# A change to a kernel

A Trainium2 kernel in raw Bass. Each change is traced through the code before it is run; then its result is given, and at the end why.

## The inputs

From the reference program:

~~~python
D_MODEL = 1024
BATCH = 1
SEQ = 256
DEPTH = 2
MLA_HEADS = 4
MLA_NOPE = 128
MLA_ROPE = 64
MLA_V = 128
MLA_Q_RANK = 384
MLA_KV_RANK = 256
ROPE_THETA = 10000.0
DIFF_HEADS = 4
DIFF_QK = 64
DIFF_V = 2 * DIFF_QK
MIX_WIDTH = MLA_HEADS * MLA_V + DIFF_HEADS * DIFF_V
IN_SIZES = (MLA_Q_RANK, MLA_KV_RANK, MLA_ROPE,
            DIFF_HEADS * 2 * DIFF_QK, DIFF_HEADS * 2 * DIFF_QK, DIFF_HEADS * DIFF_V)
IN_COLS = MLA_Q_RANK + MLA_KV_RANK + MLA_ROPE + 3 * DIFF_HEADS * 2 * DIFF_QK
NUM_BUCKETS = 32
MAX_DISTANCE = 128
D_FF_DENSE = 2816
N_EXPERTS = 8
TOP_K = 2
D_FF_EXPERT = 3584
N_DENSE = (DEPTH + 1) // 2
N_MOE = DEPTH // 2
DN_ALPHA = (2 * DEPTH) ** 0.25
DN_BETA = (8 * DEPTH) ** -0.25
BLOCK_Q = 128
PLE_DIM = 256
N_EVEN = (DEPTH + 1) // 2
N_ODD = DEPTH // 2
RG_WIDTH = 512
RG_BLOCKS = 8
RG_BLOCK = RG_WIDTH // RG_BLOCKS
RG_CONV = 4
RG_C = 8.0
ML_HEADS = 4
ML_HEAD_DIM = 128
ML_WIDTH = ML_HEADS * ML_HEAD_DIM
ML_CONV = 4
ML_CHUNK = 64
AT_HEADS = 16
def setup_inputs(seed=0):
    out = dict(first_inputs(seed))
    for name, value in second_inputs(seed + 1).items():
        if name != "x":
            out[name + "_2"] = value
    return out
def setup_inputs(seed=0):
    import zlib
    import numpy as np
    out = dict(_drawn_inputs(seed))
    spreads = {}
    factors = {'mla_q_norm': 8.0,
     'mla_kv_norm': 8.0,
     'diff_lambda': 2.745,
     'diff_norm': 6.262,
     'norm_ple_2': 5.795,
     'rg_b_a_2': 8.0,
     'rg_b_x_2': 8.0,
     'ml_conv_b_2': 7.6,
     'at_q_norm_2': 8.0,
     'at_k_norm_2': 8.0,
     'at_sinks_2': 52.279,
     'ff_conv_b_2': 4.494}
    for name, (base, spread) in spreads.items():
        noise = np.random.default_rng([zlib.crc32(name.encode()), seed]).standard_normal(out[name].shape)
        drawn = base * np.exp(spread * noise) if base else spread * noise
        out[name] = __import__('jax').numpy.asarray(drawn.astype(out[name].dtype))
    for name, factor in factors.items():
        out[name] = (out[name] * factor).astype(out[name].dtype)
    return out
~~~

## The kernel

This version passes the check below. Parts that the changes do not touch are left out, as marked.

~~~python
import math
from contextlib import ExitStack
import numpy as np
import concourse.bass as bass
from concourse import mybir
ALU = mybir.AluOpType
ACT = mybir.ActivationFunctionType
F = mybir.dt.float32
I32 = mybir.dt.int32
FR = mybir.dt.float32r
AX = mybir.AxisListType.X
MUL, ADD, SUB, MAX, MIN = ALU.mult, ALU.add, ALU.subtract, ALU.max, ALU.min
P = 128
CAP = 128
NP = 256 // CAP
NS = 3
NX = 4
# ... lines 18 to 31 left out
def offsets(table):
    at, out = 0, {}
    for name, n in table:
        out[name] = (at, n)
        at += n
    return out, at
# ... lines 38 to 88 left out
    def tick(self, *names):
        self.n += self.step
        self.name(*names)
        return self.sem, self.step
    def name(self, *names):
        if self.draft:
            self.known.update((x, self.n) for x in names)
    def of(self, name):
        return self.sem, (self.known.get(name, self.step) if self.draft else self.known[name])
    def last(self):
        return self.sem, self.n
class Stream:
    def __init__(self):
        self.loads, self.units, self.un, self.ld = [], [], {}, {}
        self.pos, self.held = 0, {}
    def add(self, name, src, shape, by="cols", ring=NS):
        self.pos %= ring
        m, slot = len(self.loads), self.pos
        self.loads.append((src, shape, by, slot, self.held.get(slot), len(self.units)))
# ... lines 108 to 110 left out
        self.un[name] = [len(self.units), len(self.units) + 1]
        self.units += [(m, 0), (m, 1)]
# ... lines 113 to 134 left out
def all_loads(d):
# ... lines 136 to 150 left out
    w.moe_end = len(w.loads), len(w.units)
# ... lines 152 to 179 left out
def again_loads(d):
    w = Stream()
    moe_loads(d, w)
    w.moe_end = len(w.loads), len(w.units)
    return w
def build(nc, d, out):
    known, draft = {}, bass.Bass()
    dd = {name: draft.dram_tensor(f"d_{name}", x.shape, x.dtype, kind="Internal").ap() for name, x in d.items()}
    for nc_, d_, out_ in ((draft, dd, draft.dram_tensor("d_out", out.shape, F, kind="Internal").ap()), (nc, d, out)):
        with ExitStack() as ctx:
            program(nc_, ctx, d_, out_, known, nc_ is draft)
class Side:
    def __init__(self, sig, tag, w, slots):
        self.pe, self.act, self.dve, self.pool = (sig(f"{x}_done{tag}") for x in ("pe", "act", "dve", "pool"))
        self.w_hi, self.w_lo = sig(f"w_hi{tag}"), sig(f"w_lo{tag}")
# ... lines 195 to 197 left out
def program(nc, ctx, d, out, known, draft):
    T, V, A, G, Y = nc.tensor, nc.vector, nc.scalar, nc.gpsimd, nc.sync
    def sb(name, shape, dt=F):
# ... lines 201 to 220 left out
    AR = sb("arena", [P, AREA])
# ... lines 222 to 225 left out
    XD = nc.dram_tensor("token_rows", (1536, 1024), F, kind="Internal").ap()
    YD = nc.dram_tensor("expert_rows", (896, 1024), F, kind="Internal").ap()
    PSM = ctx.enter_context(nc.psum_tensor("psum", [P, 8, 512], F))
    XX, YY, CK = (XH, XL), (YH, YL), (YH[:, 3:5, :], YL[:, 3:5, :])
# ... lines 230 to 232 left out
    main = Side(sig, "", all_loads(d), NS + NX)
    more = Side(sig, "_again", again_loads(d), NS + NX)
    pe, act, dve, pool = main.pe, main.act, main.dve, main.pool
    un = main.w.un
# ... lines 237 to 264 left out
    def claim_bank(b, but=()):
# ... lines 266 to 281 left out
    def hold_clock(b, n, first=None, second=None):
        ps, w, x = take(b), ones if first is None else first, C("ones") if second is None else second
        for _ in range(n):
            i = T.matmul(ps[:, 0:256], w, x, start=True, stop=True)
        name = ("held", b, pe.n)
        i.then_inc(*pe.tick(name))
        empties(b, (pe, name))
# ... lines 289 to 292 left out
    def raw_half(s, n):
        m, h = s.w.units[n]
# ... lines 295 to 299 left out
    def unit(s, n):
        m, _ = s.w.units[n]
        _, (a, b), by, _, _, _ = s.w.loads[m]
        a, b = (a, b // 2) if by == "cols" else (a // 2, b)
        return tuple(x[:, n % NU, 0:a * b].rearrange("p (a b) -> p a b", a=a) for x in (WH, WL))
    def load_to(s, m):
        while s.dma_at < m:
            i = s.dma_at
            src, _, by, q, before, u0 = s.w.loads[i]
            if before is not None:
                Y.wait_ge(*s.w_lo.of(s.w.loads[before][5] + 1))
# ... lines 311 to 314 left out
    def hi_to(s, n, end=None):
        while s.hi_at < min(n, len(s.w.units) if end is None else end):
            i = s.hi_at
            m, h = s.w.units[i]
            if h == 0:
                A.wait_ge(*s.landed[s.w.loads[m][3]].of(m))
            if i >= NU:
                A.wait_ge(*s.pe.of(("unit", i - NU)))
            A.activation(unit(s, i)[0], raw_half(s, i), ACT.Copy).then_inc(*s.w_hi.tick(i))
            s.hi_at += 1
    def lo_to(s, n, end=None):
        while s.lo_at < min(n, len(s.w.units) if end is None else end):
            i = s.lo_at
            hi, lo = unit(s, i)
            V.wait_ge(*s.w_hi.of(i))
            V.tensor_tensor(lo, raw_half(s, i), hi.bitcast(F), SUB).then_inc(*s.w_lo.tick(i))
            s.lo_at += 1
    def gemm_a(ps, s, n, c0, x, kn, xw=None):
        w = unit(s, n)
        T.wait_ge(*s.w_lo.of(n))
# ... lines 335 to 342 left out
    def step_b(ps, x, w, first, last):
        T.matmul(ps, x[0], w[0], start=first, stop=False)
        T.matmul(ps, x[0], w[1], start=False, stop=False)
        return T.matmul(ps, x[1], w[0], start=False, stop=last)
# ... lines 347 to 350 left out
    def at_t(x, k, t):
        return tuple(h[:, k, t * P:(t + 1) * P] for h in x)
    def act_x(st, c):
        A.activation(XH[:, 2 * c:2 * c + 2, :], XT[:, 2 * c:2 * c + 2, :], ACT.Copy).then_inc(*act.tick(f"{st}.xh{c}"))
    def dve_x(st, c):
        V.wait_ge(*act.of(f"{st}.xh{c}"))
        V.tensor_tensor(XL[:, 2 * c:2 * c + 2, :], XT[:, 2 * c:2 * c + 2, :], XH[:, 2 * c:2 * c + 2, :].bitcast(F),
                        SUB).then_inc(*dve.tick(f"{st}.x{c}"))
# ... lines 359 to 393 left out
    def dve_keep(st, ab, scale, bias):
# ... lines 395 to 401 left out
        for c in range(4):
            s = slice(2 * c, 2 * c + 2)
            V.wait_ge(*act.of(f"{st}.h1{c}"))
            V.tensor_tensor(XL[:, s, :], XT[:, s, :], XH[:, s, :].bitcast(F), SUB).then_inc(*dve.tick(f"{st}.x{c}"))
# ... lines 406 to 421 left out
    def pe_sums(name, i, groups, two):
        ps, hd = claim(i), 2 if two else 1
        w = len(groups) * hd
        for t in range(2):
            for n, chunks in enumerate(groups):
                for c, sq in enumerate(chunks):
# ... lines 428 to 431 left out
    def dve_scales(name, i, w, inv_n, eps, at=256):
        ps = pair(i)
        val, r, w1, w2 = (SC[:, o:o + 2 * w] for o in (at, at + 2 * w, at + 4 * w, at + 6 * w))
# ... lines 435 to 437 left out
        elif isinstance(inv_n, list):
            for n, (x, y) in enumerate(zip(inv_n, eps)):
# ... lines 440 to 446 left out
    def scales_at(w, at=256):
        return SC[:, at + 2 * w:at + 4 * w].rearrange("p (t n) -> p t n", t=2)
# ... lines 449 to 465 left out
        V.tensor_reduce(nm, L, AX, MAX, negate=True).then_inc(*dve.tick(f"{st}.m{u}"))
# ... lines 467 to 509 left out
    def dve_ln_z(st, Z, t):
        _, mv, y, _, _, _, _, _ = norm_tiles(t)
        V.tensor_scalar(half(Z, t, 0), half(Z, t, 0), mv[:, 0:1], y, SUB, MUL).then_inc(*dve.tick(f"{st}.z{t}0"))
# ... lines 513 to 515 left out
        A.activation(half(Z, t, 1), half(Z, t, 1), ACT.Identity, scale=y, bias=nb).then_inc(*act.tick(f"{st}.z{t}1"))
# ... lines 517 to 524 left out
        l, which = n // 2, n % 2 + 1
# ... lines 526 to 533 left out
        A.activation(half(Z, t, h), half(X, t, h), ACT.Square, scale=1.0 / 32, accum_out=ss[:, h:h + 1]
                     ).then_inc(*act.tick(f"{st}.sq{t}"))
# ... lines 536 to 557 left out
    def dve_rows(st, banks, t, b):
        V.wait_ge(*act.of(f"{st}.h{t}{b}"))
        s = slice(t * P, (t + 1) * P)
        V.tensor_tensor(XL[:, 4 * b:4 * b + 4, s], heads(bk(banks[t][b]), 4), XH[:, 4 * b:4 * b + 4, s].bitcast(F), SUB
# ... lines 562 to 565 left out
        A.activation(junk, half(X, t, b), ACT.Square, scale=1.0 / 32, accum_out=ss[:, b:b + 1]).then_inc(*act.tick(f"{st}.ms"))
# ... lines 567 to 639 left out
    def pe_project(st, pairs, x, ready, between, turn, order=range(8), early=False, blocks=False):
# ... lines 641 to 645 left out
        def step(n, t, h):
            u = us[n]
            return step_b(pp[t][:, h * 512:(h + 1) * 512], at_t(x(order[n]), order[n], t),
                          tuple(q[:, 0, h * 512:(h + 1) * 512] for q in unit(main, u)), n == 0, n == 7)
        if blocks:
            for t in range(2):
                claim(pairs[t])
                for n in range(4):
                    T.wait_ge(*main.w_lo.of(us[n]))
# ... lines 655 to 657 left out
                    if t:
                        i.then_inc(*pe.tick(("unit", us[n])))
        for n in range(4 if blocks else 0, 4):
            T.wait_ge(*main.w_lo.of(us[n]))
# ... lines 662 to 665 left out
            i.then_inc(*pe.tick(("unit", us[n])))
            if n in between:
                between[n]()
        for t in range(2):
            for h in range(2):
                for n in range(4, 8):
                    if (t, h) == (0, 0):
                        T.wait_ge(*main.w_lo.of(us[n]))
# ... lines 674 to 676 left out
                    names = [("unit", us[n])] if t and h else []
                    if n == 7:
                        names.append(f"{st}.r{t}{h}")
# ... lines 680 to 705 left out
    def pe_mixer(l):
# ... lines 707 to 712 left out
        def chunk(n, c, ps, xw=None):
            u = un[f"{st}.in{n}"][c]
            gemm_a(ps[:, c * 256:(c + 1) * 256], main, u, 0, XX, 8, xw).then_inc(*pe.tick(("unit", u), f"{st}.in{n}"))
# ... lines 716 to 737 left out
        if l == 0:
            T.wait_ge(*x_in.of("all"))
            hold_clock(7, 4, XT[:, 0, 0:P], XT[:, 1, :])
# ... lines 741 to 781 left out
        for n in range(2):
            for h, u in enumerate(un[f"{st}.dv{n}"]):
                w = unit(main, u)
                T.wait_ge(*main.w_lo.of(u))
                for k in range(2):
                    kk = 4 * n + 2 * h + k
                    for t in range(2):
                        x = step_b(pv[:, t * 512:(t + 1) * 512], at_t(XX, kk, t), tuple(q[:, k, :] for q in w), kk == 0, kk == 7)
                x.then_inc(*pe.tick(("unit", u), f"{st}.dv"))
                if (n, h) == (1, 0):
                    ps = take(1)
                    T.wait_ge(*act.of(f"{st}.sq2"))
                    for t in range(2):
                        for i, chunks in enumerate(((0, 1, 2), (3, 4))):
# ... lines 796 to 812 left out
        def up(i, ws):
            ps = claim(i)
            for m, u in enumerate(un[f"{st}.uq{ws}"]):
                for c in range(2):
                    x = gemm_a(ps[:, (2 * m + c) * 256:(2 * m + c + 1) * 256], main, u, c * P, YY, 3)
                x.then_inc(*pe.tick(("unit", u), f"{st}.uq{ws}"))
# ... lines 819 to 840 left out
        second = up(3, 1)
        av_diff(0)
        next(second)
        av_diff(1)
        next(second)
# ... lines 846 to 851 left out
        x.then_inc(*pe.tick(("unit", uk), f"{st}.uk"))
# ... lines 853 to 862 left out
        ps, w = claim(2), unit(main, uv)
        T.wait_ge(*main.w_lo.of(uv))
        for t in range(2):
            for k in range(2):
                x = step_b(ps[:, t * 512:(t + 1) * 512], at_t(CK, k, t), tuple(q[:, k, :] for q in w), k == 0, k == 1)
        x.then_inc(*pe.tick(("unit", uv), f"{st}.uv"))
# ... lines 869 to 908 left out
        def turn(t):
            pe_turn(f"{st}ln", ar(0, 2, 1024), (0, 3), t)
            if t == 0:
                hold_clock(7, (7, 5)[l])
# ... lines 913 to 919 left out
        if l == 0:
            hold_clock(2, 4)
    def act_mixer(l):
# ... lines 923 to 931 left out
        def latent(n, b):
# ... lines 933 to 937 left out
            for i, c in enumerate(cs):
# ... lines 939 to 1025 left out
    def dve_mixer(l, xr):
# ... lines 1027 to 1051 left out
        def latent(n, b):
            V.wait_ge(*act.of(f"{st}.yh{n}"))
            for i, c in enumerate((2 * n, 2 * n + 1) if n < 2 else (4,)):
                sc = S(f"qn{l}")[:, c:c + 1] if c < 3 else S(f"kvn{l}")[:, c - 3:c - 2]
                V.scalar_tensor_tensor(YL[:, c, :], bk(b)[:, i * 256:(i + 1) * 256], sc, YH[:, c, :].bitcast(F), MUL, SUB
# ... lines 1057 to 1067 left out
        V.tensor_tensor(LAM[:, 4:5], LAM[:, 3:4], LAM[:, 2:3], SUB).then_inc(*dve.tick())
# ... lines 1069 to 1097 left out
        for n, (x, y) in enumerate(((192.0 / 384, 192e-6), (1.0 / 256, 1e-6))):
# ... lines 1099 to 1116 left out
        def turned(t):
            V.wait_ge(*act.of(f"{st}.dh{t}"))
            V.scalar_tensor_tensor(XL[:, 4:8, t * P:(t + 1) * P], heads(bk(2 + t), 4), DNL,
                                   XH[:, 4:8, t * P:(t + 1) * P].bitcast(F), MUL, SUB).then_inc(*dve.tick(f"{st}.d{t}"))
# ... lines 1121 to 1150 left out
        def values(t, b):
            V.wait_ge(*act.of(f"{st}.ah{t}"))
            s = slice(t * P, (t + 1) * P)
            V.tensor_tensor(XL[:, 0:4, s], heads(bk(b), 4), XH[:, 0:4, s].bitcast(F), SUB).then_inc(*dve.tick(f"{st}.a{t}"))
# ... lines 1155 to 1169 left out
    def pe_ffn(st, nj, xw, gu, yp, tail, turn, between={}):
        def y(t, h):
            return pair(yp[t])[:, h * 512:(h + 1) * 512]
        def step(j, c, t, h):
            k = j % 2
            o = k * 512 + c * 256 + t * P
            return step_b(y(t, h), (YHf[:, o:o + P], YLf[:, o:o + P]),
                          tuple(q[:, 0, h * 512:(h + 1) * 512] for q in unit(main, un[f"{st}.d{j}"][c])),
                          j == 0 and c == 0, j == nj - 1 and c == 1)
        def down(j):
            T.wait_ge(*dve.of(f"{st}.hl{j}"))
            if j == 0:
                claim(yp[0])
                claim(yp[1])
            for c, u in enumerate(un[f"{st}.d{j}"]):
                T.wait_ge(*main.w_lo.of(u))
                for t in range(2):
                    for h in range(2):
                        i = step(j, c, t, h)
                i.then_inc(*pe.tick(("unit", u), f"{st}.down{j}"))
        for j in range(nj):
            ps = claim(gu[j % 2])
            for n, name in enumerate("gu"):
                for c, u in enumerate(un[f"{st}.{name}{j}"]):
                    i = gemm_a(ps[:, n * 512 + c * 256:n * 512 + (c + 1) * 256], main, u, 0, XX, 8,
                               xw if (j, n, c) == (0, 0, 0) else None)
                    i.then_inc(*pe.tick(("unit", u), f"{st}.{name}{j}"))
# ... lines 1197 to 1199 left out
            if 0 < j <= nj - tail:
                down(j - 1)
        last = [(j, c) for j in range(nj - tail, nj) for c in range(2)]
        for t in range(2):
            for h in range(2):
                for j, c in last:
                    u = un[f"{st}.d{j}"][c]
                    if (t, h) == (0, 0):
                        T.wait_ge(*main.w_lo.of(u))
                        T.wait_ge(*dve.of(f"{st}.hl{j}"))
                    i = step(j, c, t, h)
                    names = [("unit", u)] if t and h else []
                    if (j, c) == last[-1]:
                        names.append(f"{st}.y{t}{h}")
# ... lines 1214 to 1222 left out
    def act_hidden_hi(st, j):
        h, _, _, hh, _ = ffn_tiles(j)
        A.wait_ge(*dve.of(f"{st}.h{j}"))
        if j > 1:
            A.wait_ge(*pe.of(f"{st}.down{j - 2}"))
        A.activation(hh, h, ACT.Copy).then_inc(*act.tick(f"{st}.hh{j}"))
    def dve_hidden(st, j, gu):
# ... lines 1230 to 1237 left out
        V.tensor_tensor(hl, h, hh.bitcast(F), SUB).then_inc(*dve.tick(f"{st}.hl{j}"))
# ... lines 1239 to 1396 left out
    SE, GC8 = ar(4096, 2, CAP), ar(4352, 8)
    XE = [x.rearrange("p a b -> p (a b)")[:, 0:8 * CAP].rearrange("p (k c) -> p k c", k=8) for x in XX]
    YE = [x.rearrange("p a b -> p (a b)")[:, 1024:2048] for x in XX]
    ST = [x[:, 4, :] for x in YY]
    HH = [[x[:, k * 512:(k + 1) * 512] for x in (YHf, YLf)] for k in range(2)]
    GU = [[PSM[:, 2 * k + m, :] for m in range(2)] for k in range(2)]
    YB, TB, MB = [PSM[:, 4 + h, :] for h in range(2)], PSM[:, 6, :], PSM[:, 7, :]
# ... lines 1404 to 1408 left out
    def pe_router():
# ... lines 1410 to 1419 left out
        hold_clock(2 + 1, 4)
# ... lines 1421 to 1430 left out
        hold_clock(3, 3)
# ... lines 1432 to 1437 left out
    def dve_router():
# ... lines 1439 to 1461 left out
        V.tensor_tensor(RSM[:, 0:2], tv[:, :, 1], tv[:, :, 0], SUB).then_inc(*dve.tick("mo.df"))
# ... lines 1463 to 1465 left out
    def dve_gates():
# ... lines 1467 to 1483 left out
        V.tensor_scalar(RSM[:, 9:10], RSM[:, 8:9], float(CAP), None, ALU.is_gt).then_inc(*dve.tick())
        V.wait_ge(*dve.last())
        V.tensor_copy(FL[:, 1:2], RSM[:, 9:10]).then_inc(*dve.tick("mo.flag"))
    def dve_places():
        def each(x):
            return x.rearrange("p (r t e) -> p r t e", r=2, t=2)
        kept, at, both, row = EQ[:, 0:16], EQ[:, 16:32], EQ[:, 32:64], EQ[:, 64:96]
        back, in7, to, in8, spare = (EQ[:, 96 + 4 * n:100 + 4 * n] for n in range(5))
        te = "p (t e) -> p t e"
        V.tensor_scalar(kept, RPOS, float(CAP), None, ALU.is_lt).then_inc(*dve.tick())
        V.scalar_tensor_tensor(at.rearrange(te, t=2), C("iota")[:, 0:8].unsqueeze(1).to_broadcast([P, 2, 8]), 128.0,
# ... lines 1495 to 1501 left out
        for r in range(2):
            V.tensor_tensor(row[:, 16 * r:16 * r + 16], both[:, 16 * r:16 * r + 16], at, MUL).then_inc(*dve.tick())
# ... lines 1504 to 1513 left out
        V.tensor_tensor(to, to, in8, SUB).then_inc(*dve.tick())
# ... lines 1515 to 1543 left out
    def gather_bank(e, b):
        return YB[1] if (e, b) == (0, 1) else MB
    def scatter_bank(e, n):
        return bk(n) if e == 7 else MB
    def by_matrix(s, e):
        return s is more or e == 7
    def pe_experts(s):
# ... lines 1551 to 1559 left out
                T.transpose(MB[:, t * P:(t + 1) * P], SE[:, t, :], ident)
            for t in range(2):
                i = T.matmul(MB[:, 256:257], SE[:, t, :], RGATE[:, t * 8 + e:t * 8 + e + 1], start=t == 0, stop=t == 1)
            i.then_inc(*s.pe.tick(f"st{e}"))
            mb[:] = [(s.act, f"st{e}")]
        def gather(e, b):
            to = gather_bank(e, b)
            if to is MB:
                take_mb()
            if s is main and e:
                T.wait_ge(*rows_in.of(e))
                for k in range(4):
                    i = T.transpose(to[:, k * CAP:(k + 1) * CAP], XS[:, (4 * b + k) * P:(4 * b + k + 1) * P], ident)
            else:
                for k in range(4):
                    for t in range(2):
                        i = T.matmul(to[:, k * CAP:(k + 1) * CAP], X[:, t, (4 * b + k) * P:(4 * b + k + 1) * P], SE[:, t, :],
                                     start=t == 0, stop=t == 1)
            i.then_inc(*s.pe.tick(f"xe{e}.{b}"))
            if to is MB:
                mb[:] = [(s.dve, f"xe{e}.{b}")]
        def scatter(e, n):
            t, h = n // 2, n % 2
            to = scatter_bank(e, n)
            T.wait_ge(*s.dve.of(f"y{e}.{h}"))
            if e < 7:
                take_mb()
            for z in range(2):
                i = T.matmul(to, ST[e % 2][:, t * P:(t + 1) * P], YE[z][:, h * 512:(h + 1) * 512], start=z == 0, stop=z == 1)
            i.then_inc(*s.pe.tick(f"sc{e}.{n}"))
            if e < 7:
                mb[:] = [(s.dve, f"sc{e}.{n}")]
        def turn(e, j):
            k = (e + j) % 2
            T.wait_ge(*s.dve.of(f"h{e}.{j}"))
            if (e, j) != (0, 0):
                T.wait_ge(*s.dve.of(f"hl{e}.{j - 1}" if j else f"hl{e - 1}.6"))
            for c in range(4):
                i = T.transpose(TB[:, c * P:(c + 1) * P], HT[k][:, c * P:(c + 1) * P], ident)
            i.then_inc(*s.pe.tick(f"ht{e}.{j}"))
        def product(e, j, m):
            for n in range(2):
                if (j, m) == (0, 0):
                    T.wait_ge(*s.dve.of(f"xe{e}.{n}"))
                for c, u in enumerate(s.w.un[f"{'gu'[m]}{e}.{j}.{n}"]):
                    w = unit(s, u)
                    T.wait_ge(*s.w_lo.of(u))
                    for k in range(2):
                        kk = 4 * n + 2 * c + k
                        i = step_b(GU[(e + j) % 2][m], tuple(x[:, kk, :] for x in XE), tuple(q[:, k, :] for q in w), kk == 0, kk == 7)
                    i.then_inc(*s.pe.tick(("unit", u), f"{'gu'[m]}{e}.{j}"))
        def down(e, j, ns=range(2)):
            T.wait_ge(*s.dve.of(f"hl{e}.{j}"))
            if j == 0 and e > 0:
                T.wait_ge(*(s.dve if by_matrix(s, e - 1) else s.act).of(f"y{e - 1}.1"))
            for n in ns:
                for c, u in enumerate(s.w.un[f"d{e}.{j}.{n}"]):
                    w, o = unit(s, u), (2 * n + c) * P
                    T.wait_ge(*s.w_lo.of(u))
                    for h in range(2):
# ... lines 1620 to 1625 stand in the diff
        T.wait_ge(*s.dve.of("sel0"))
        gather(0, 0)
        gather(0, 1)
        for e in range(8):
            for j in range(7):
                if (e, j) > (0, 1):
                    T.wait_ge(*s.dve.of(f"h{e}.{j - 2}" if j > 1 else f"h{e - 1}.{j + 5}"))
                product(e, j, 0)
                if (e, j) == (0, 0) and by_matrix(s, 0):
                    prepare(0)
                if j:
                    turn(e, j - 1)
                if e > 0 and j in (1, 2) and by_matrix(s, e - 1):
                    scatter(e - 1, 2 * j - 2)
                product(e, j, 1)
                if e > 0 and j in (1, 2) and by_matrix(s, e - 1):
                    scatter(e - 1, 2 * j - 1)
                if 0 < j < 6:
                    down(e, j - 1)
                if j == 4 and e < 7 and by_matrix(s, e + 1):
                    prepare(e + 1)
            if e < 7:
                gather(e + 1, 0)
            down(e, 5, (0,))
            turn(e, 6)
# ... lines 1651 to 1658 stand in the diff
    def act_experts(s):
        end = s.w.moe_end[1]
        def prepared(e):
            A.wait_ge(*s.pe.of(f"st{e}"))
            A.activation(ST[e % 2], MB[:, 0:256], ACT.Copy).then_inc(*s.act.tick())
            A.activation(GC8[:, e:e + 1], MB[:, 256:257], ACT.Copy).then_inc(*s.act.tick(f"st{e}"))
        def gathered(e, b):
            A.wait_ge(*s.pe.of(f"xe{e}.{b}"))
            A.activation(XE[0][:, 4 * b:4 * b + 4, :], gather_bank(e, b).rearrange("p (k c) -> p k c", k=4), ACT.Copy
                         ).then_inc(*s.act.tick(f"xe{e}.{b}"))
        def turned(e, j):
            A.wait_ge(*s.pe.of(f"ht{e}.{j}"))
            A.activation(HH[(e + j) % 2][0], TB, ACT.Copy).then_inc(*s.act.tick(f"hh{e}.{j}"))
        def silu(e, j):
            A.wait_ge(*s.pe.of(f"g{e}.{j}"))
            A.activation(TH[(e + j) % 2], GU[(e + j) % 2][0], ACT.Silu).then_inc(*s.act.tick(f"g{e}.{j}"))
        gathered(0, 0)
        gathered(0, 1)
        for e in range(8):
            for j in range(7):
                hi_to(s, s.w.un[f"g{e}.{j}.1"][1] + NU, end)
                silu(e, j)
                if (e, j) == (0, 0) and by_matrix(s, 0):
                    prepared(0)
                if j:
                    turned(e, j - 1)
                if s is main and (e, j) == (1, 3):
                    read_flag(A)
                    act_load_ln(3, [(dve, "m1ln.X1")])
                hi_to(s, s.w.un[f"u{e}.{j}.1"][1] + NU, end)
                if j == 4 and e < 7 and by_matrix(s, e + 1):
                    hi_to(s, s.w.un[f"d{e}.{j - 1}.1"][1] + NU, end)
                    prepared(e + 1)
            if e < 7:
                gathered(e + 1, 0)
            hi_to(s, s.w.un[f"d{e}.5.0"][1] + NU, end)
            turned(e, 6)
            hi_to(s, s.w.un[f"d{e}.5.1"][1] + NU, end)
# ... lines 1697 to 1707 stand in the diff
        def select(e):
            if s is main and e:
                V.wait_ge(*pe.of("xe0.1"))
            elif e > 0:
                V.wait_ge(*s.pe.of(f"xe{e - 1}.1"))
                V.wait_ge(*s.pe.of(f"st{e - 1}"))
            for t in range(2):
                n, io = t * 8 + e, C("iota")[:, o:o + CAP]
                V.tensor_scalar(SE[:, t, :], io, RPOS[:, n:n + 1], RMSK[:, n:n + 1], ALU.is_equal, MUL
                                ).then_inc(*s.dve.tick(f"sel{e}"))
        def gathered(e, b):
            V.wait_ge(*s.act.of(f"xe{e}.{b}"))
            V.tensor_tensor(XE[1][:, 4 * b:4 * b + 4, :], gather_bank(e, b).rearrange("p (k c) -> p k c", k=4),
                            XE[0][:, 4 * b:4 * b + 4, :].bitcast(F), SUB).then_inc(*s.dve.tick(f"xe{e}.{b}"))
        def turned(e, j):
            V.wait_ge(*s.act.of(f"hh{e}.{j}"))
            V.tensor_tensor(HH[(e + j) % 2][1], TB, HH[(e + j) % 2][0].bitcast(F), SUB).then_inc(*s.dve.tick(f"hl{e}.{j}"))
        def hidden(e, j):
            V.wait_ge(*s.pe.of(f"u{e}.{j}"))
            V.wait_ge(*s.act.of(f"g{e}.{j}"))
            if not by_matrix(s, e):
                V.tensor_tensor(HT[(e + j) % 2], TH[(e + j) % 2], GU[(e + j) % 2][1], MUL).then_inc(*s.dve.tick(f"h{e}.{j}"))
                return
            if j == 0:
                V.wait_ge(*s.act.of(f"st{e}"))
            V.scalar_tensor_tensor(HT[(e + j) % 2], TH[(e + j) % 2], GC8[:, e:e + 1], GU[(e + j) % 2][1], MUL, MUL
                                   ).then_inc(*s.dve.tick(f"h{e}.{j}"))
        def scattered(e, n):
            t, h = n // 2, n % 2
            a = ACC[:, t, h * 512:(h + 1) * 512]
            V.wait_ge(*s.pe.of(f"sc{e}.{n}"))
            if s is main:
                V.wait_ge(*dve.of(f"back{2 + t}"))
# ... lines 1741 to 1746 stand in the diff
            V.wait_ge(*act.of(f"mo.acc{t}"))
            if n > 1:
                V.wait_ge(*dve.of(f"back{n - 2}"))
            V.scalar_tensor_tensor(ACC[:, t, :], BACK[n], GEFF[:, n:n + 1], ACC[:, t, :], MUL, ADD).then_inc(*dve.tick(f"back{n}"))
        places = dve_places()
        select(0)
        if s is main:
            dve_gates()
        gathered(0, 0)
        gathered(0, 1)
        for e in range(8):
            for j in range(7):
                lo_to(s, s.w.un[f"g{e}.{j}.1"][1] + NU, end)
                if j:
                    turned(e, j - 1)
                if e > 0 and j in (1, 2) and by_matrix(s, e - 1):
                    scattered(e - 1, 2 * j - 2)
                lo_to(s, s.w.un[f"u{e}.{j}.1"][1] + NU, end)
                hidden(e, j)
                if e > 0 and j in (1, 2) and by_matrix(s, e - 1):
                    scattered(e - 1, 2 * j - 1)
                if s is main and e == 0 and j in (1, 2):
                    next(places, None)
                if s is main and e == 7 and 1 < j < 6:
                    returned(j - 2)
                if j == 3 and e < 7 and by_matrix(s, e + 1):
                    select(e + 1)
                if s is main and (e, j) == (1, 3):
                    read_flag(V)
            if e < 7:
                gathered(e + 1, 0)
            lo_to(s, s.w.un[f"d{e}.5.0"][1] + NU, end)
            turned(e, 6)
            lo_to(s, s.w.un[f"d{e}.5.1"][1] + NU, end)
# ... lines 1781 to 1793 stand in the diff
        second[eng.engine] = eng.value_load(FL[0:1, 1:2])
    def again(eng, body):
        eng.wait_ge(*dve.of("end"))
# ... lines 1797 to 1809 stand in the diff
                ps = take(4 + 2 * t + b)
                T.wait_ge(*dve.of(f"nm0.z{t}{b}"))
                T.wait_ge(*dve.of("nm0.d"))
                for k in range(4):
                    x = T.matmul(ps[:, k * P:(k + 1) * P], Z[:, t, (4 * b + k) * P:(4 * b + k + 1) * P], NM0D[:, t, :],
                                 start=True, stop=True)
                x.then_inc(*pe.tick(f"nm0.T{t}{b}"))
# ... lines 1817 to 1826 stand in the diff
            for t in range(2):
                A.wait_ge(*pe.of(f"nm0.T{t}{b}"))
                A.activation(XH[:, 4 * b:4 * b + 4, t * P:(t + 1) * P], heads(bk(4 + 2 * t + b), 4), ACT.Copy
                             ).then_inc(*act.tick(f"nm0.h{t}{b}"))
        for b in range(2):
            for t in range(2):
                A.wait_ge(*dve.of(f"nm0.x{t}{b}"))
                A.activation(XT[:, 4 * b:4 * b + 4, t * P:(t + 1) * P], heads(bk(4 + 2 * t + b), 4), ACT.Copy
# ... lines 1835 to 1840 stand in the diff
                V.bn_stats(stats[:, h, :], half(ACC, t, h)).then_inc(*dve.tick())
        V.wait_ge(*dve.last())
        for t in range(2):
            stats, mv = norm_tiles(t)[0:2]
            V.bn_aggr(mv, stats).then_inc(*dve.tick())
        V.wait_ge(*dve.last())
        V.tensor_scalar(v, var, 1e-5, None, ADD).then_inc(*dve.tick())
        rsqrt(y, v, x1, hv)
        V.wait_ge(*dve.last())
        V.wait_ge(*ln_in.of(("ln", 3)))
        for t, h in ((0, 0), (0, 1), (1, 0), (1, 1)):
            c = slice(h * 512, (h + 1) * 512)
            x = half(X, t, h)
            V.scalar_tensor_tensor(x, half(ACC, t, h), N2[:, t, 12:13], LG[:, 0, c], SUB, MUL).then_inc(*dve.tick())
            V.wait_ge(*dve.last())
            V.scalar_tensor_tensor(x, x, N2[:, t, 14:15], LG[:, 1, c], MUL, ADD).then_inc(*dve.tick(f"moln.X{t}{h}"))
        V.wait_ge(*act.of("nm0.v"))
        V.wait_ge(*dve.last())
        for h in range(2):
            for t in range(2):
                dve_gain("nm0", ar(0, 2, 1024), t, h, NM0)
        for t in range(2):
            V.wait_ge(*act.of(f"nm0.sq{t}"))
        V.scalar_tensor_tensor(v, N2[:, :, 18], 1e-6, N2[:, :, 19], ADD, ADD).then_inc(*dve.tick())
        rsqrt(y, v, x1, hv)
        V.wait_ge(*dve.last())
        for t in range(2):
            V.tensor_scalar(NM0D[:, t, :], ident, N2[:, t, 14:15], None, MUL).then_inc(*dve.tick("nm0.d"))
        lo_to(main, un["hy.xr0"][1] + 1)
        for b in range(2):
            for t in range(2):
                V.wait_ge(*act.of(f"nm0.h{t}{b}"))
                s = slice(t * P, (t + 1) * P)
                V.tensor_tensor(XL[:, 4 * b:4 * b + 4, s], heads(bk(4 + 2 * t + b), 4), XH[:, 4 * b:4 * b + 4, s].bitcast(F), SUB
                                ).then_inc(*dve.tick(f"nm0.x{t}{b}"))
    XR, GR, QK, GZ, OO = ar(0, 4, 256), ar(1024, 4, 256), ar(2048, 8, 256), ar(5120, 4, 256), ar(5120, 4, 256)
    HV, XC, QC = ar(4096, 2, 512), ar(6144, 4, 256), ar(7168, 8, 256)
    TR, TI, AA = ar(9216, 4, 256), ar(10240, 4, 256), ar(11264, 4, 256)
    HL, HP = [ar(12288, 4, 128), QK[:, 0:4, :]], [ar(13312, 4, 128), QK[:, 4:8, :]]
    R = [ar(12800 + 256 * n, 256)[0:4, :] for n in range(4)]
    IFS, IFE, IFL, IFQ, IFW = (ar(13824 + 16 * n, 2, 8)[:, :, 0:(4 if n else 8)] for n in range(5))
    GC, EM = SC[:, 540:556], SC[:, 556:572]
    DN, ND, DD = SC[:, 576:584], SC[:, 584:592], SC[:, 592:600]
    def pe_hybrid():
        def proj(i, name, between=(), xw=None):
            ps = claim(i)
            for c, u in enumerate(un[f"hy.{name}0"] + un[f"hy.{name}1"]):
                x = gemm_a(ps[:, c * 256:(c + 1) * 256], main, u, 0, XX, 8, xw if c == 0 else None)
                x.then_inc(*pe.tick(("unit", u), f"hy.{name}"))
                if c < len(between) and between[c]:
                    between[c]()
            drained(i, (act, f"hy.{name}"))
        def gate_inputs():
            ps, wif = claim(1), S("wif").rearrange("p (k n) -> p k n", k=8)
            T.wait_ge(*dve.of("par"))
            T.wait_ge(*act.of("nm0.k"))
            for t in range(2):
                o = ps[:, t * 8:(t + 1) * 8]
                for k in range(8):
                    T.matmul(o, XT[:, k, t * P:(t + 1) * P], wif[:, k, :], start=k == 0, stop=False)
# ... lines 1901 to 1982 left out
        for n in range(2):
            for h, u in enumerate(un[f"hy.v{n}"]):
                w = unit(main, u)
                T.wait_ge(*main.w_lo.of(u))
                for k in range(2):
                    kk = 4 * n + 2 * h + k
                    for t in range(2):
                        x = step_b(ps[:, t * 512:(t + 1) * 512], at_t(XX, kk, t), tuple(q[:, k, :] for q in w), kk == 0, kk == 7)
                x.then_inc(*pe.tick(("unit", u), "hy.v"))
# ... lines 1992 to 2002 left out
    def act_hybrid():
        bn, u0 = S("bin"), un["hy.xr0"][0] + NU
# ... lines 2005 to 2060 left out
        A.activation(flat(TR), flat(TR), ACT.Sqrt, scale=-1.0).then_inc(*act.tick("hy.sqrt"))
# ... lines 2062 to 2064 left out
        A.activation(flat(GZ), flat(GR), ACT.Square, scale=math.sqrt(0.044715)).then_inc(*act.tick("hy.g2"))
        hi_to(main, u0 + 18)
        A.wait_ge(*dve.of("hy.gin"))
        A.activation(flat(GZ), flat(GZ), ACT.Tanh, scale=GELU_C).then_inc(*act.tick("hy.gt"))
# ... lines 2069 to 2098 left out
    def dve_hybrid():
        u0 = un["hy.xr0"][0] + NU
# ... lines 2101 to 2163 left out
        V.scalar_tensor_tensor(IFL, IFS[:, :, 4:8], 0.0, IFL, MIN, SUB).then_inc(*dve.tick("hy.lf"))
# ... lines 2165 to 2169 left out
        V.tensor_tensor(R[0], pair(1)[0:4, 0:256], R[1], SUB).then_inc(*dve.tick("hy.ri"))
# ... lines 2171 to 2216 left out
        for c in range(2):
            V.wait_ge(*act.of(f"hyo.xh{c}"))
            V.tensor_tensor(YL[:, 2 * c:2 * c + 2, :], MT[:, 2 * c:2 * c + 2, :], YH[:, 2 * c:2 * c + 2, :].bitcast(F), SUB
# ... lines 2220 to 2247 left out
    def pe_window():
        def qk(n, c, xw=None):
# ... lines 2250 to 2254 left out
            x.then_inc(*pe.tick(("unit", u), f"wi.qk{n}{c // 2}"))
# ... lines 2256 to 2264 left out
        def rope(n):
            for i, b in enumerate(RO_BANKS[n]):
# ... lines 2267 to 2278 left out
        def values(h):
            u = un["wi.v"][h]
            w = unit(main, u)
            if h == 0:
                claim(0)
            T.wait_ge(*main.w_lo.of(u))
            for t in range(2):
                for k in range(4):
                    x = step_b(bk(t)[:, 0:256], at_t(XX, 4 * h + k, t), tuple(q[:, k, :] for q in w),
                               h == 0 and k == 0, h == 1 and k == 3)
            x.then_inc(*pe.tick(("unit", u), "wi.v"))
            drained(0, (act, "wi.v"))
        def logits(u):
# ... lines 2292 to 2297 left out
            for i, gr in enumerate((u // 2,) if t else (u // 2, u // 2 + 1)):
# ... lines 2299 to 2387 left out
    def act_window():
# ... lines 2389 to 2405 left out
        def turned(u):
            A.wait_ge(*pe.of(f"wi.T{u}"))
            w = 512 // (P * (u % 2 + 1))
            for i, b in enumerate(PT_BANKS[u]):
# ... lines 2410 to 2455 left out
    def dve_window():
# ... lines 2457 to 2468 left out
        def sines(n):
            V.wait_ge(*pe.of(f"wi.ro{n}"))
            for i, b in enumerate(RO_BANKS[n]):
# ... lines 2472 to 2484 left out
        def masked(u):
# ... lines 2486 to 2490 left out
            for i, b in enumerate(LG_BANKS[u]):
# ... lines 2492 to 2534 left out
        def rows(g, t):
            V.wait_ge(*act.of(f"wi.h{g}{t}"))
            h = XH[:, 4 * g:4 * g + 4, t * P:(t + 1) * P]
            V.tensor_tensor(XL[:, 4 * g:4 * g + 4, t * P:(t + 1) * P], heads(bk(WZ_BANK[g][t]), 4), h.bitcast(F), SUB
# ... lines 2539 to 2593 left out
    def pe_ple(l, turn):
        st, Z = f"p{l}", ar(8192, 2, 1024)
        uq, up = un[f"{st}.q"], un[f"{st}.p"]
        def extra(t):
            ps = claim(PLE_P[l][t])
            T.wait_ge(*main.w_lo.of(uq[t]))
            for h in range(2):
                T.wait_ge(*main.w_lo.of(up[h]))
                for k in range(2):
                    x = step_b(ps[:, h * 512:(h + 1) * 512], tuple(q[:, k, :] for q in unit(main, uq[t])),
                               tuple(q[:, k, :] for q in unit(main, up[h])), k == 0, k == 1)
            x.then_inc(*pe.tick(f"{st}.pp{t}", *([("unit", u) for u in uq + up] if t else [])))
# ... lines 2606 to 2650 left out
        A.activation(half(TG, t, h), res(PLE_O[l], t, h), ACT.Tanh, scale=NH[:, t:t + 1]).then_inc(*act.tick(f"{st}.t{t}{h}"))
# ... lines 2652 to 2665 left out
    def of(sem, st):
        return lambda t, h: [(sem, f"{st}{t}{h}")]
    def tensor_program():
        def turn(t):
            pe_turn("f0ln", ar(4096, 2, 1024), (0, 3), t)
            if t == 0:
                hold_clock(7, 7)
# ... lines 2673 to 2676 left out
        hold_clock(2, 3)
# ... lines 2678 to 2681 left out
        again(T, lambda: pe_experts(more))
        for i in range(4):
            drained(i, (dve, "end"))
# ... lines 2685 to 2694 left out
        for t in range(2):
            drained(FFN_Y[1][t], (dve, f"np1.a{t}1"))
        pe_ple(1, None)
    def scalar_program():
        A.dma_start(XT[:, :, :], d["xT"].rearrange("(k p) n -> p k n", p=P)).then_inc(*x_in.tick("all"))
        A.dma_start(CT[:, :], d["consts"]).then_inc(*consts_in.tick())
        A.dma_start(SM[:, :], d["smalls"]).then_inc(*consts_in.tick("all"))
        A.dma_start(X[:, :, :], d["x"].rearrange("(t p) n -> p t n", p=P)).then_inc(*res_in.tick("all"))
        A.dma_start(POS[:, :], d["positions"].partition_broadcast(P)).then_inc(*pos_in.tick("all"))
        A.dma_start(BV[:, :], d["b_v"].partition_broadcast(P)).then_inc(*b_v_in.tick("all"))
        act_load_ln(0, [])
        A.wait_ge(*x_in.of("all"))
        act_x("m0i", 0)
        act_x("m0i", 1)
        hi_to(main, 1)
        act_x("m0i", 2)
        act_x("m0i", 3)
        act_mixer(0)
        act_ffn("f0", 11, 2, act_swiglu)
        act_norm_x("f0ln", ar(4096, 2, 1024), (0, 3), S("g20"), S("b20"))
        act_mixer(1)
        act_router()
        act_experts(main)
        again(A, lambda: act_experts(more))
        act_out()
        act_hybrid()
        for l in range(2):
            st, o2 = f"c{l}", un[f"p{l}.o2"][0] + NU
            act_rows_norm(f"nf{l}", NF, [ar(8192 + 512 * n, 512) for n in range(4)],
                          lambda: hi_to(main, un[f"{st}.g0"][0] + 4))
            act_vector(("nf1", "np1")[l], 0, GAIN[("nf1", "np1")[l]])
            act_ffn(st, 12, 1, act_conv(st))
            act_ple_rows(l)
            hi_to(main, o2)
            if l == 0:
                act_ple(0, 0, 0)
                act_ple(0, 0, 1)
                act_ple(0, 1, 0)
                act_rows("nm1", NM1, 0, 0)
                act_rows("nm1", NM1, 0, 1)
                act_ple(0, 1, 1)
                act_rows("nm1", NM1, 1, 0)
                act_rows("nm1", NM1, 1, 1)
                for t in range(2):
                    for h in range(2):
                        act_mean_square("nm1", half(TG, t, h), t, h, f"p0.X{t}{h}")
                act_window()
        for t in range(2):
            for h in range(2):
                act_ple(1, t, h)
    def vector_program():
        for c in range(2):
            dve_x("m0i", c)
        lo_to(main, 1)
        for c in (2, 3):
            dve_x("m0i", c)
        dve_mixer(0, [(res_in, "all")])
        dve_ffn("f0", 11, 2, F0_GU, dve_swiglu)
        dve_norm_x("f0ln", ar(4096, 2, 1024), (0, 3), S("g20"), S("b20"), bank(F0_Y),
# ... lines 2754 to 2761 stand in the diff
            st = f"c{l}"
            o = ("hy", "wi")[l]
            op = ((1, 3), (1, 3))[l]
            dve_rows_norm(f"nf{l}", NF, ar(0, 2, 1024), GAIN[f"nf{l}"], lambda t, h: res(op, t, h), of(pe, f"{o}.r"), True)
            dve_ffn(st, 12, 1, FFN_GU[l], dve_conv(st, l, FFN_GU[l]))
            lo_to(main, un[f"{st}.d11"][0] + NU)
            dve_ple_rows(l)
            dve_rows_scale(f"np{l}", NV, NR, NW1, NW2)
            V.wait_ge(*dve.last())
            V.tensor_scalar(NH, NR, 0.5, None, MUL).then_inc(*dve.tick(f"np{l}.rh"))
            lo_to(main, un[f"p{l}.o2"][0] + NU)
            if l == 0:
                Z = ar(2048, 2, 1024)
                V.wait_ge(*act.of("nm1.v"))
                for t in range(2):
                    for h in range(2):
                        dve_ple(0, t, h)
                        V.wait_ge(*dve.last())
                        dve_gain("nm1", Z, t, h, flat(Tz))
                for t in range(2):
                    for b in range(2):
                        dve_rows("nm1", NM1, t, b)
                dve_window()
        for t in range(2):
            for h in range(2):
                dve_ple(1, t, h)
    def gpsimd_program():
        pool_bias()
        pool_ln("m0ln", ar(0, 2, 1024), 0, "f0.hl0")
        pool_rows()
        pool_ln("f0ln", ar(4096, 2, 1024), 1, "f0ln.x3")
        pool_experts()
    def sync_program():
        load_to(main, main.w.ld["g2.0.0"])
        read_flag(Y)
        load_to(main, main.w.moe_end[0])
        again(Y, lambda: load_to(more, len(more.w.loads)))
        load_to(main, len(main.w.loads))
        for t in range(2):
            for h in range(2):
                Y.wait_ge(*dve.of(f"p1.X{t}{h}"))
                Y.dma_start(out[t * P:(t + 1) * P, h * 512:(h + 1) * 512], half(X, t, h)).then_inc(*out_done.tick("all"))
        Y.wait_ge(*out_done.of("all"))
    block = ctx.enter_context(nc.Block())
    @block.tensor
    def _(e):
        tensor_program()
    @block.vector
    def _(e):
        vector_program()
    @block.scalar
    def _(e):
        scalar_program()
    @block.gpsimd
    def _(e):
        gpsimd_program()
    @block.sync
    def _(e):
        sync_program()
# ... lines 2821 to 2891 left out
def kernel(**inputs):
# ... lines 2893 to 2900 left out
    d["scratch"] = nc.dram_tensor("scratch", (4, 384), F, kind="Internal").ap()
    out = nc.dram_tensor("out_0", (256, 1024), F, kind="ExternalOutput").ap()
# ... lines 2903 to 2905 left out
~~~

## The check

Each version is built for the chip and then run in the instruction-level simulator with its race detector on. The run must end, and the outputs must be finite and agree with the reference within bounds. A version can fail by a data race, a semaphore race, a deadlock, NaN or inf, wrong values, a read of memory that it has not written, or a refusal by the build. The simulator fills memory that was never written with NaN and refuses most reads of bytes that still belong to an earlier tile.

## Change 1, to the kernel above

~~~diff
--- before.py
+++ after.py
@@ -1620,6 +1620,21 @@
                         i = step_b(YB[h], tuple(x[:, o:o + P] for x in HH[(e + j) % 2]),
                                    tuple(q[:, 0, h * 512:(h + 1) * 512] for q in w), (j, n, c) == (0, 0, 0), (j, n, c) == (6, 1, 1))
                     i.then_inc(*s.pe.tick(("unit", u), f"down{e}.{j}"))
+        def down_last():
+            T.wait_ge(*s.dve.of("hl7.6"))
+            units = [u for n in range(2) for u in s.w.un[f"d7.6.{n}"]]
+            for h in range(2):
+                for c, u in enumerate(units):
+                    w = unit(s, u)
+                    if h == 0:
+                        T.wait_ge(*s.w_lo.of(u))
+                    i = step_b(YB[h], tuple(x[:, c * P:c * P + P] for x in HH[1]), tuple(q[:, 0, h * 512:(h + 1) * 512] for q in w),
+                               False, c == 3)
+                    names = [("unit", u)] if h else []
+                    if c == 3:
+                        names.append(f"down7.6.{h}")
+                    if names:
+                        i.then_inc(*s.pe.tick(*names))
         for i in range(4):
             claim(i)
         T.wait_ge(*dve.of("m1ln.X1"))
@@ -1651,8 +1666,9 @@
             down(e, 5, (1,))
             if e < 7:
                 gather(e + 1, 1)
-            down(e, 6)
-        for n in range(4):
+                down(e, 6)
+        down_last()
+        for n in (0, 2, 1, 3):
             scatter(7, n)
         for i in range(4):
             drained(i, (s.dve, "end"))
@@ -1697,11 +1713,14 @@
             if e < 7:
                 gathered(e + 1, 1)
             hi_to(s, s.w.un[f"d{e}.6.1"][1] + NU, end)
-            A.wait_ge(*s.pe.of(f"down{e}.6"))
+            if e < 7:
+                A.wait_ge(*s.pe.of(f"down{e}.6"))
             if not by_matrix(s, e) and e > 0:
                 A.wait_ge(*rows_out.of(e - 1))
             for h in range(2):
                 y = YE[0] if by_matrix(s, e) else YS
+                if e == 7:
+                    A.wait_ge(*s.pe.of(f"down7.6.{h}"))
                 A.activation(y[:, h * 512:(h + 1) * 512], YB[h], ACT.Copy).then_inc(*s.act.tick(f"y{e}.{h}"))
     def dve_experts(s, o):
         end = s.w.moe_end[1]
@@ -1741,6 +1760,11 @@
             elif e > 0:
                 V.wait_ge(*s.dve.of(f"sc{e - 1}.{n}"))
             V.tensor_tensor(a, a, scatter_bank(e, n), ADD).then_inc(*s.dve.tick(f"sc{e}.{n}"))
+        def given(e):
+            for h in range(2):
+                V.wait_ge(*s.act.of(f"y{e}.{h}"))
+                V.tensor_tensor(YE[1][:, h * 512:(h + 1) * 512], YB[h], YE[0][:, h * 512:(h + 1) * 512].bitcast(F), SUB
+                                ).then_inc(*s.dve.tick(f"y{e}.{h}"))
         def returned(n):
             t = n % 2
             V.wait_ge(*back_in[n].of(n))
@@ -1781,13 +1805,14 @@
             if e < 7:
                 gathered(e + 1, 1)
             lo_to(s, s.w.un[f"d{e}.6.1"][1] + NU, end)
-            for h in range(2 if by_matrix(s, e) else 0):
-                V.wait_ge(*s.act.of(f"y{e}.{h}"))
-                V.tensor_tensor(YE[1][:, h * 512:(h + 1) * 512], YB[h], YE[0][:, h * 512:(h + 1) * 512].bitcast(F), SUB
-                                ).then_inc(*s.dve.tick(f"y{e}.{h}"))
-        for n in range(4):
-            scattered(7, n)
-        s.dve.name("end")
+            if e < 7 and by_matrix(s, e):
+                given(e)
+        def last():
+            given(7)
+            for n in (0, 2, 1, 3):
+                scattered(7, n)
+            s.dve.name("end")
+        return last
     second = {}
     def read_flag(eng):
         eng.wait_ge(*dve.of("mo.flag"))
@@ -1797,13 +1822,21 @@
         with eng.If(second[eng.engine] == 1):
             body()
             eng.wait_ge(*more.dve.of("end"))
+    def again_dve(last):
+        at = dve.n
+        with V.If(second[V.engine] == 1):
+            last()
+            dve_experts(more, CAP)()
+        dve.n = at
+        with V.Else():
+            last()
     N2 = SC[:, 0:48].rearrange("p (t n) -> p t n", t=2)
     NM0, NM0D = flat(XT[:, 0:4, :]), ar(2048, 2, 128)
     def pe_out():
         pe_vector("nm0", 2)
         pe_vector("nf0", 0)
         pe_vector("np0", 1)
-        hold_clock(7, 18)
+        hold_clock(7, 9)
         Z = ar(0, 2, 1024)
         for b in range(2):
             for t in range(2):
@@ -1817,10 +1850,10 @@
                 empties(4 + 2 * t + b, (dve, f"nm0.x{t}{b}"), (act, f"nm0.k{t}{b}"))
     def act_out():
         act_vector("nm0", 2, NM0)
-        hi_to(main, un["hy.xr0"][1] + 1)
         for t in range(2):
             for h in range(2):
                 act_square("nm0", ar(8192, 2, 1024), t, h, of(dve, "moln.X"))
+        hi_to(main, un["hy.xr0"][1] + 1)
         act_vector("nf0", 0, GAIN["nf0"])
         act_vector("np0", 1, GAIN["np0"])
         for b in range(2):
@@ -1835,6 +1868,7 @@
                              ).then_inc(*act.tick(f"nm0.k{t}{b}", "nm0.k"))
     def dve_out():
         var, y, x1, hv, v = (N2[:, :, n] for n in (13, 14, 15, 16, 20))
+        V.wait_ge(*dve.of("end"))
         for t in range(2):
             stats = norm_tiles(t)[0]
             for h in range(2):
@@ -2754,8 +2788,7 @@
                    lambda t, h: [(pe, f"f0.y{t}{h}"), (pool, f"m0ln.X{t}")])
         dve_mixer(1, [(pool, "f0ln.X1")])
         dve_router()
-        dve_experts(main, 0)
-        again(V, lambda: dve_experts(more, CAP))
+        again_dve(dve_experts(main, 0))
         dve_out()
         dve_hybrid()
         for l in range(2):
~~~

### Trace

**Step 1. Hunks, in order.**
- 1620: adds `down_last`. It covers HH[1], the four units of `d7.6.*` and YB[0]/YB[1] (PSUM banks 4 and 5), with new names `down7.6.0` and `down7.6.1`.
- 1651: expert 7 skips `down(7, 6)` and calls `down_last`. The scatter order becomes 0, 2, 1, 3 (banks 0 to 3).
- 1697: ACT's wait on `down{e}.6` holds only for e < 7. For e = 7 it waits per half.
- 1741 and 1781: `given` is factored out. The tail of `dve_experts` becomes a returned closure `last`.
- 1797: `again_dve` puts `last` in both branches, with `dve.n` reset between them.
- Same hunk: `hold_clock(7, 18)` becomes 9.
- 1817: `hi_to` in `act_out` moves after the squares.
- 1835: `dve_out` first waits for `dve.of("end")`.
- 2754: the caller changes to match.

**Step 2. Arithmetic of `down_last`.** For e = 7, j = 6, `(e + j) % 2` = 1, so `HH[1]` is right. The old offsets `(2 * n + c) * P` were 0, 128, 256, 384. The new `c * P` over four listed units gives the same. `start` was true only at (0,0,0), so False is right here. The old stop fell at (6,1,1), which is c == 3. Each half gets four `step_b` calls, so both sums are complete. The operands are the old ones in another order.

**Step 3. Are four units held at once without a deadlock?** h = 0 waits for `w_lo` of all four units u0..u3 before any is released in h = 1. ACT makes unit i after `pe.of(("unit", i - NU))`. For u3 that needs u3 - NU to precede u0, so NU must be at least 4. NU's line is left out. `pe_project` waits for `us[4]` to `us[7]` in its (0,0) trip and names the units only at `t and h`, so the unchanged kernel already holds four. `pe_ffn` with tail 2 does too. The ring therefore has at least four slots. ACT's and DVE's conversions for `d7.6.1` are issued before they wait for `down7.6.h` or `y7.h`, so no circle closes.

**Step 4. Semaphore values on PE.** h = 0, c = 0..2 have no names and no tick. h = 0, c = 3 ticks `down7.6.0`. h = 1, c = 0..2 tick their units, and c = 3 ticks the last unit with `down7.6.1`. Matmuls complete in program order, as the Trainium skill's TensorE page states, so each count covers the earlier products. The old name `down7.6` is gone. The only printed wait on it, `A.wait_ge(*s.pe.of(f"down{e}.6"))`, is now under `if e < 7`. A reader in the left-out pool code cannot be checked.

**Step 5. Bank collisions in the new overlap.** ACT reads YB[0] (bank 4) after `down7.6.0` while PE writes YB[1] (bank 5). DVE's first `given` trip reads bank 4 after `y7.0`, while ACT may read bank 5. DVE reads bank 5 only after `y7.1`. Scatters 0 and 2 write banks 0 and 2. Their old contents, GU[0][0] and GU[1][0], were read by silu and `hidden`; PE waited for `h7.6` in `turn(7, 6)`. All pairs fall in different banks or behind a wait.

**Step 6. Scatter order.** n = 0: t = 0, h = 0, wait `y7.0`. n = 2: t = 1, h = 0, same wait. n = 1 and n = 3 wait for `y7.1`. `YE` halves are columns 0:512 and 512:1024, so scatters 0 and 2 read only the finished half while ACT and DVE write the other. DVE takes 0, 2, 1, 3 too, waiting for `sc7.n`, so the counts rise in the order waited for. Each `a` is a separate part of ACC, and `back{2 + t}` was ticked in `returned` at (7,4) and (7,5).

**Step 7. The two copies of `last`.** Let `at` be N. In the If, `given(7)` ticks N+1 and N+2, and `scattered` ticks N+3 to N+6; `end` is N+6. The body for `more` ticks `more.dve`: `dve_gates`, `returned` and the `next(places, None)` calls are under `s is main`. `dve_places()` is stepped by `next`, so its call issues nothing. The reset to N makes the Else copy give the same values. Either branch raises the semaphore by six, and later waits agree. No instruction stands between If and Else. The spelling `V.Else()` has no printed precedent, a small build doubt.

**Step 8. Do other engines still meet `end`?** PE, ACT and Sync wait for `dve.of("end")` before their If. DVE runs `last()` first inside its If, so it never waits there for `more` work before supplying `end`. No circle.

**Step 9. Waits removed with `again` on V.** The old code waited for `end` before, and inside the If for `more.dve.of("end")` after the body. At entry in the taken branch, the first ACC update of `more` has no own wait at e = 0, but it waits for PE's `sc0.n`, and PE waited for main `end`; that closes. SE's overwrite by `select(0)` comes after V's waits for `sc7.n`, later in PE's order than its SE reads.

At exit nothing replaces `more.dve.of("end")`. `dve_out` waits for main `dve` at N+6, passed long before, then `V.bn_stats(stats[:, h, :], half(ACC, t, h))` reads ACC that `more` has just written. The Trainium skill's VectorE page says the DRAIN does not make a same-engine read after write safe. So the taken branch has a read-after-write race on ACC.

**Step 10. Is that branch run?** The flag is `RSM[:, 8:9] > 128`, written to `FL`. With 256 tokens, top 2 and 8 experts the mean load is 64; over 128 needs an expert chosen by over half the tokens. The factors listed touch no router weight. That makes the branch unlikely, though the routing values cannot be formed here. With flag 0 the new wait in `dve_out` orders ACC fully.

**Step 11. `act_out` and the clock.** ACT's squares wait for `moln.X`, which DVE issues before `lo_to(main, ...)`. DVE waits for `nm0.sq`, then `w_hi`, the order in which ACT now does them. PE's `nm0.T` needs DVE ticks only from before that `lo_to`. No circle. In the untaken path DVE's `end` wait is met by its own earlier adds. Nine held matmuls instead of eighteen only shorten a dummy run; name and bank are unchanged.

**Step 12. Weighing.** One real defect shows: the missing wait for `more.dve` end, met only if an expert overflows 128 places. On the ordinary path the riskiest access is ACT's read of YB[0] while PE is still adding to YB[1], closed by `A.wait_ge(*s.pe.of(f"down7.6.{h}"))` and separate banks. The forecast is a pass, with the data race as the main alternative, then a build objection to the Else.

Verdict before the run: it passes the check (chance of passing: 77 in 100).

### Result

The version passed the check.

## Why change 1 passed

A near version failed with a data race:

~~~text
RaceCondition: Single-core race (core 0)
READ(arena) without proper synchronization with prior op WRITE(arena) which is DVE instruction #1374, but this READ is only synchronized with DVE instructions through #1373.
Prior Instruction I-23895 : DVE TensorTensor wait:S[dve_done]>=563 out=[dt.float32@arena_set:[[14336, 128], [1, 512]]] in=[dt.float32@arena_set:[[14336, 128], [1, 512]], dt.float32@psum_set:[[4096, 128], [1, 512]]] op=AluOpType.add  update:S[dve_done]++1
Current Instruction I-23906 : DVE BNStats out=[dt.float32@SC_set:[[1024, 128], [1, 6]]] in=[dt.float32@arena_set:[[14336, 128], [1, 512]]]  update:S[dve_done]++1
~~~

From that version to this one:

~~~diff
--- before.py
+++ after.py
@@ -1869,4 +1869,5 @@
     def dve_out():
         var, y, x1, hv, v = (N2[:, :, n] for n in (13, 14, 15, 16, 20))
+        V.wait_ge(*dve.of("end"))
         for t in range(2):
             stats = norm_tiles(t)[0]
~~~

The place that could most easily break is the hand-over of `ACC` from the closing adds of `last()` to `dve_out`. The old `again` made the Vector engine wait for `dve.of("end")` before its `If`. The new `again_dve` has no such wait, and `last()` only names `end` after four adds. The first `V.bn_stats(stats[:, h, :], half(ACC, t, h))` therefore needs `V.wait_ge(*dve.of("end"))`, which this version has.

The near version lacks only that line. Its message names a DVE TensorTensor add into the arena (I-23895, instruction #1374, updating `dve_done`) and a BNStats read of the arena (I-23906) synchronised only through #1373. The add is one of main's `scattered(7, n)`, likely n = 0; which branch ran is not printed.

The rule is in the message, and the Trainium skill's VectorE page agrees: the DRAIN does not make a same-engine read-after-write safe.

The other overlap holds too: ACT copies `YB[h]` only after `down7.6.{h}`, and during the copy of `YB[0]` the tensor engine adds only to the bank of `YB[1]`.

If the flag is 1, `more`'s last adds tick `more.dve`, and the old wait on its `end` is gone for the Vector engine. Nothing printed orders them before `bn_stats`. Nothing printed shows that branch run.

On a chip. No chip run of this version is shown, and a pass in the simulator leaves that open.

The trace in hindsight. The forecast was right. Step 10 decided it: with flag 0 "the new wait in `dve_out` orders ACC fully", which is exactly the line the near version lacks. Step 5 is false in "were read by silu and `hidden`": banks 0 and 2 are `GU[0][0]` and `GU[1][0]`, read only by `silu`; `hidden` reads `GU[...][1]`, banks 1 and 3. Its wait on `h7.6` still covers them, since `hidden` waits for ACT's `g`. The pass settles the build doubt about `V.Else()` and any left-out reader of `down7.6` that the build would look up. The second fault, step 9's missing wait for `more.dve` `end`, stands in this passing version; the pass does not clear it, and step 10's claim that the branch is unlikely was a guess about routing.

To carry over. When a conditional helper that waited on a semaphore is replaced so that an engine's own last writes move into its branches, check that the next read on that same engine waits for them, separately for each branch and each semaphore they tick.
